# A change to a kernel

A Trainium2 kernel in Tile for eight cores. Each change is traced through the code before it is run; then its result is given, and at the end why.

## The inputs

From the reference program:

~~~python
D_MODEL = 1024
BATCH = 1
SEQ = 256
DEPTH = 1
CHUNK = 64
N_LEFT_CHUNKS = 8
BAND = (N_LEFT_CHUNKS + 1) * CHUNK
ATT_HEADS = 8
HEAD_DIM = 64
ATT_WIDTH = ATT_HEADS * HEAD_DIM
MAX_REL = 128
SGU_BLOCK = 128
SGU_GROUPS = 8
SGU_WIDTH = 512
SGU_GROUP_DIM = SGU_WIDTH // SGU_GROUPS
IN_WIDTH = 3 * ATT_WIDTH + 2 * SGU_WIDTH
N_BRANCHES = 2
N_EXPERTS = 32
TOP_K = 4
D_EXPERT = D_MODEL
SWIGLU_LIMIT = 7.0
SWIGLU_ALPHA = 1.702
EXPERT_BLOCK = 256
N_MOD = 6
EPS = 1e-6
kernel_name = "hybrid_chunk_attn_gmlp_moe_block"
_drawn_inputs = setup_float32
def setup_float32(seed: int = 0) -> dict:
    key = jax.random.key(0)
    ks = jax.random.split(key, 26)
    L, D = DEPTH, D_MODEL
    def nrm(k, shape, scale):
        return jax.random.normal(k, shape, jnp.float32) * scale
    return {
        "x": nrm(ks[0], (BATCH, SEQ, D), 1.0),
        "c": nrm(ks[1], (BATCH, D), 1.0),
        "w_ada": nrm(ks[2], (L, D, N_MOD * D), D ** -0.5),
        "b_ada": nrm(ks[3], (L, N_MOD * D), 0.02),
        "g_pre_mix": 1.0 + nrm(ks[4], (L, D), 0.05),
        "g_post_mix": 1.0 + nrm(ks[5], (L, D), 0.05),
        "w_in": nrm(ks[6], (L, D, IN_WIDTH), D ** -0.5),
        "rel_bias": nrm(ks[7], (L, ATT_HEADS, 2 * MAX_REL + 1), 0.5),
        "sgu_ln_g": 1.0 + nrm(ks[8], (L, SGU_WIDTH), 0.05),
        "sgu_ln_b": nrm(ks[9], (L, SGU_WIDTH), 0.02),
        "w_spatial": nrm(ks[10], (L, SGU_GROUPS, SGU_BLOCK, SGU_BLOCK), 0.5 * SGU_BLOCK ** -0.5),
        "b_spatial": 1.0 + nrm(ks[11], (L, SGU_GROUPS, SGU_BLOCK), 0.1),
        "w_branch_a": nrm(ks[12], (L, ATT_WIDTH, D), ATT_WIDTH ** -0.5),
        "w_branch_b": nrm(ks[13], (L, SGU_WIDTH, D), SGU_WIDTH ** -0.5),
        "w_gate": nrm(ks[14], (L, D, N_BRANCHES * D), D ** -0.5),
        "b_gate": nrm(ks[15], (L, N_BRANCHES * D), 0.02),
        "w_out": nrm(ks[16], (L, D, D), D ** -0.5),
        "g_pre_ffn": 1.0 + nrm(ks[17], (L, D), 0.05),
        "g_post_ffn": 1.0 + nrm(ks[18], (L, D), 0.05),
        "w_router": nrm(ks[19], (L, D, N_EXPERTS), D ** -0.5),
        "b_router": nrm(ks[20], (L, N_EXPERTS), 0.01),
        "w_gate_up": nrm(ks[21], (L, N_EXPERTS, D, 2 * D_EXPERT), D ** -0.5),
        "b_gate_up": nrm(ks[22], (L, N_EXPERTS, 2 * D_EXPERT), 0.02),
        "w_down": nrm(ks[23], (L, N_EXPERTS, D_EXPERT, D), D_EXPERT ** -0.5),
        "b_down": nrm(ks[24], (L, N_EXPERTS, D), 0.02),
    }
def setup_float32(seed=0):
    import zlib
    import numpy as np
    out = dict(_drawn_inputs(seed))
    spreads = {}
    factors = {'b_gate': 4.127, 'b_gate_up': 6.096, 'b_down': 8.0, 'sgu_ln_g': 3.2, 'sgu_ln_b': 3.494}
    for name, (base, spread) in spreads.items():
        noise = np.random.default_rng([zlib.crc32(name.encode()), seed]).standard_normal(out[name].shape)
        drawn = base * np.exp(spread * noise) if base else spread * noise
        out[name] = __import__('jax').numpy.asarray(drawn.astype(out[name].dtype))
    for name, factor in factors.items():
        out[name] = (out[name] * factor).astype(out[name].dtype)
    return out
def setup_inputs():
    return {k: jnp.asarray(v).astype(jnp.bfloat16) for k, v in setup_float32(0).items()}
~~~

## The kernel

This version passes the check below. Parts that the changes do not touch are left out, as marked.

~~~python
import concourse.bass as bass
import concourse.dve_ops as dve_ops
import concourse.tile as tile
from concourse import mybir
BF = mybir.dt.bfloat16
F16 = mybir.dt.float16
F32 = mybir.dt.float32
I32 = mybir.dt.int32
AF = mybir.ActivationFunctionType
ALU = mybir.AluOpType
AX = mybir.AxisListType
PE = mybir.EngineType.PE
# ... lines 13 to 19 left out
NE = 4
WBUFS = 27
R2 = 0.7071067811865476
ALPHA = 1.702
def input_shard_spec():
    return {
        "w_ada": (None, None, ALL8),
        "b_ada": (None, ALL8),
        "w_in": (None, ALL8, None),
        "rel_bias": (None, ALL8, None),
        "sgu_ln_g": (None, ALL8),
        "sgu_ln_b": (None, ALL8),
        "w_spatial": (None, ALL8, None, None),
        "b_spatial": (None, ALL8, None),
        "w_branch_a": (None, None, ALL8),
        "w_branch_b": (None, None, ALL8),
        "w_out": (None, ALL8, None),
        "w_gate_up": (None, ALL8, None, None),
        "b_gate_up": (None, ALL8, None),
        "w_down": (None, ALL8, None, None),
        "b_down": (None, ALL8, None),
    }
def kernel(tc: tile.TileContext, ins: dict, outs: list) -> None:
    nc = tc.nc
    out = outs[0]
    with (
        tc.sbuf_pool(name="const", bufs=1) as cp,
        tc.sbuf_pool(name="wts", bufs=WBUFS) as wp,
        tc.manual_schedule(engines={PE, DVE, ACT, POOL, SP}),
    ):
        _body(tc, nc, ins, out, cp, wp)
def _body(tc, nc, ins, out, cp, wp):
    work = tc.sbuf_pool(name="work", bufs=1, reuse_waits="tile")
    sp = work.__enter__()
    mm = nc.tensor.matmul
    act = nc.scalar.activation
    ts = nc.vector.tensor_scalar
    tt = nc.vector.tensor_tensor
    stt = nc.vector.scalar_tensor_tensor
    modall = cp.tile([128, 8, 6], F32, name="modall")
    w_in = cp.tile([128, 8, 5, 64], BF, name="w_in")
    statall = cp.tile([128, 8, 4], F32, name="statall")
    yall = cp.tile([128, 8, 256], F16, name="yall")
    recv1 = [cp.tile([128, 2, 512], F16, name=f"recv1_{i}") for i in range(2)]
    h2all = cp.tile([128, 2, 1024], F16, name="h2all")
    mr = cp.tile([128, 2, NE], BF, name="mr")
# ... lines 66 to 139 stand in the diff
            units.append(("g", e, fc))
            units.append(("l", e, fc))
        for dc in range(4):
            units.append(("d", e, dc))
    wtile = {}
    def load_unit(i):
        kind, e, c = units[i]
        t = wp.tile([128, 8, 256], BF, name="wu")
        if kind == "d":
            src = ins["w_down"][0, e, :, c * 256 : (c + 1) * 256]
        else:
            o = 1024 if kind == "l" else 0
            src = ins["w_gate_up"][0, e, :, o + c * 256 : o + (c + 1) * 256]
        src = src.rearrange("(k p) c -> p k c", p=128)
        for j in range(4):
            nc.sync.dma_start(out=t[:, 2 * j : 2 * j + 2, :], in_=src[:, 2 * j : 2 * j + 2, :])
        wtile[units[i]] = t
    loaded = [0]
    def load_next():
# ... lines 159 to 166 stand in the diff
    flip = cp.tile([128, 128], BF, name="flip")
    nc.gpsimd.memset(flip[:], 0.0)
    nc.gpsimd.affine_select(out=flip[:], in_=flip[:], compare_op=ALU.not_equal, fill=1.0, base=-127, pattern=[[1, 128]], channel_multiplier=1)
    umask = cp.tile([128, 128], BF, name="umask")
    nc.gpsimd.memset(umask[:], 1.0)
    nc.gpsimd.affine_select(out=umask[:], in_=umask[:], compare_op=ALU.is_gt, fill=0.0, base=0, pattern=[[1, 128]], channel_multiplier=-1)
    iota = cp.tile([128, 256], BF, name="iota")
    nc.gpsimd.iota(iota[:], pattern=[[1, 256]], base=0, channel_multiplier=0, allow_small_or_imprecise_dtypes=True)
    mhalf = cp.tile([128, 2], F32, name="mhalf")
    nc.vector.memset(mhalf[:], -0.5)
    onesb = cp.tile([128, 128], BF, name="onesb")
    nc.vector.memset(onesb[:], 1.0)
    mrow = cp.tile([1, 2, 128], BF, name="mrow")
# ... lines 180 to 182 left out
    idb = cp.tile([128, 128], BF, name="idb")
    nc.vector.tensor_copy(idb[:], idf[:])
    idh = cp.tile([128, 128], F16, name="idh")
    nc.vector.tensor_copy(idh[:], idf[:])
    gsum = cp.tile([128, 4, 32], F32, name="gsum")
    selh = cp.tile([128, 2, 2, 16], F16, name="selh")
    selv = sp.tile([32, 4, 2, 4, 32], F16, name="selv")
    tmp32 = sp.tile([128, 32], F32, name="tmp32")
    tmp16 = sp.tile([128, 16], F32, name="tmp16")
    def constants():
        nc.vector.tensor_reduce(out=tmp32[:], in_=idf[:].rearrange("p (q t) -> p t q", q=4), axis=AX.X, op=ALU.add)
        ts(gsum[:], tmp32[:].unsqueeze(1).to_broadcast([128, 4, 32]), 1.0 / 1024, None, ALU.mult)
        nc.vector.tensor_reduce(out=tmp16[:], in_=idf[:].rearrange("p (r t) -> p t r", r=8), axis=AX.X, op=ALU.add)
# ... lines 196 to 198 left out
        for hc in range(2):
            src = idh[0:32, 0:32].rearrange("m (v q h) -> m h v q", v=4, q=4)[:, hc]
            nc.vector.tensor_copy(selv[:, :, hc], src.unsqueeze(3).to_broadcast([32, 4, 4, 32]))
    with tc.collective(
        replica_groups=RG,
        shared_outs=[modall[:], w_in[:], statall[:], yall[:], h2all[:], mr[:], gr[:], outall[:]] + [r[:] for r in recv1] + [r[:] for r in recv2],
        sems=13,
    ) as cc:
        s_mod, s_win, s_stat, s_y, s_r1, s_h2, s_m, s_g, s_out = cc.sems[0:9]
        s_r2 = cc.sems[9:13]
# ... lines 209 to 214 stand in the diff
            stt(sqj[:, 1, :], x[:, 1, :], 1.0, x[:, 1, :], ALU.mult, ALU.mult, accum_out=ssx[:, 1:2])
# ... lines 216 to 235 stand in the diff
            def mod_mm(j2):
                for j in (2 * j2, 2 * j2 + 1):
                    for k in range(8):
                        mm(pm[:, j, :], lhsT=w_ada[j2][:, k, (j % 2) * 128 : (j % 2) * 128 + 128], rhs=cact[:, k, :], start=k == 0, stop=k == 7)
            def x_tr(h):
                for k in range(8):
                    nc.tensor.transpose(xt[k // 4][:, k % 4, h * 128 : (h + 1) * 128], xs[:, h, k * 128 : (k + 1) * 128], idh[:])
# ... lines 243 to 248 left out
            tt(modc[:], pm[:, :, 0], vc[:, 8:14], ALU.add)
            tt(modc[:], modc[:], pm[:, :, 1], ALU.add)
            inc = cc.remote_dma_broadcast_einops(modall[:], modc[:], remote_sem=s_mod, repeat="R p f -> S p R f")
            cc.wait_inc(s_mod, inc, acquire=[modall[:]])
            wsend = sp.tile([128, 8, 5, 64], BF, name="wsend")
            nc.vector.tensor_copy(wsend[:, :, 0:3, :], wrow[:, 0:3].rearrange("p j s c -> p s j c"))
# ... lines 255 to 273 stand in the diff
            hT = sp.tile([128, 8, 256], F16, name="hT")
            for k in range(8):
                src = xt[k // 4][:, k % 4, :]
                if k % 2 == 0:
# ... lines 278 to 292 stand in the diff
                    mm(pvz[h][:], lhsT=hT[:, k, h * 128 : (h + 1) * 128], rhs=w_in[:, k, 2:5:2, :], start=k == 0, stop=k == 7)
            ev = sp.tile([128, 2, 64], F32, name="ev")
            gv = sp.tile([128, 2, 64], F32, name="gv")
            stat = sp.tile([128, 4], F32, name="stat")
            sqv = sp.tile([128, 64], F32, name="sqv")
            v_sb = sp.tile([128, 2, 64], F16, name="v_sb")
            for h in range(2):
                act(ev[:, h, :], pvz[h][:, 1, :], AF.Erf, scale=R2)
                stt(gv[:, h, :], ev[:, h, :], 1.0, pvz[h][:, 1, :], ALU.add, ALU.mult, accum_out=stat[:, h : h + 1])
            for h in range(2):
                act(sqv[:], gv[:, h, :], AF.Square, accum_out=stat[:, 2 + h : 3 + h])
            inc = cc.remote_dma_broadcast_einops(statall[:], stat[:], remote_sem=s_stat, repeat="R p f -> S p R f")
            cc.wait_inc(s_stat, inc, acquire=[statall[:]])
            pqk = ps([128, 256])
            for k in range(8):
                mm(pqk[:], lhsT=w_in[:, k, 0:2, :], rhs=hT[:, k, :], start=k == 0, stop=k == 7)
            qT = sp.tile([64, 256], F16, name="qT")
# ... lines 310 to 320 stand in the diff
                o = sc[:, off : off + 128]
                mm(o, lhsT=hk[:, hi, :], rhs=flip[:], start=True, stop=False)
# ... lines 323 to 328 stand in the diff
            pn = sp.tile([128, 384], F16, name="pn")
            spans = ((0, 128), (128, 384))
# ... lines 331 to 352 stand in the diff
            ts(mu[:], ssum[:], 1.0 / 512, None, ALU.mult)
            var = sp.tile([128, 2], F32, name="var")
            tt(var[:], mu[:, 0:2], mu[:, 0:2], ALU.mult)
# ... lines 356 to 398 stand in the diff
            pba = ps([128, 256])
            pbb = ps([128, 256])
            for r in range(8):
                mm(pba[:], lhsT=w_br[0:64, r, :], rhs=yall[0:64, r, :], start=r == 0, stop=r == 7)
                mm(pbb[:], lhsT=w_br[64:128, r, :], rhs=yall[64:128, r, :], start=r == 0, stop=r == 7)
            ma = sp.tile([128, 256], F32, name="ma")
            mb = sp.tile([128, 256], F32, name="mb")
            tt(ma[:], gate[:, 0, :], pba[:], ALU.mult)
            tt(mb[:], gate[:, 1, :], pbb[:], ALU.mult)
            mg = sp.tile([128, 2, 8, 16], F16, name="mg")
            tok = "p (s h t) -> p s h t"
            tt(mg[:].rearrange("p h s t -> p s h t"), ma[:].rearrange(tok, s=8, h=2), mb[:].rearrange(tok, s=8, h=2), ALU.add)
            yp = [sp.tile([128, 2, 512], F16, name=f"yp{n}") for n in range(2)]
            inc = 0
            for n in range(2):
                for h in range(2):
                    py = ps([128, 512])
                    mm(py[:], lhsT=mg[:, h, :, :], rhs=w_o[:, n * 512 : (n + 1) * 512], start=True, stop=True)
                    if h == 0:
                        nc.vector.tensor_copy(yp[n][:, h, :], py[:])
                    else:
                        act(yp[n][:, h, :], py[:], AF.Identity)
                inc += cc.remote_dma_broadcast_einops(recv1[n][:], yp[n][:], remote_sem=s_r1, rearrange="R (S t) h c -> S (R t) h c")
            cc.wait_inc(s_r1, inc, acquire=[r[:] for r in recv1])
            tp2 = ps([128, 64], BF)
            nc.tensor.transpose(tp2[:], v2[:], idb[0:64, 0:64])
# ... lines 425 to 430 stand in the diff
                    mm(pyo[q * 32 : (q + 1) * 32, :], lhsT=selh[:, h, :, :], rhs=recv1[q // 2][:, h, (q % 2) * 256 : (q % 2) * 256 + 256],
                       start=h == 0, stop=h == 1, tile_position=(0, q * 32))
            t1 = sp.tile([128, 256], F32, name="t1")
            act(jk[0][:], pyo[:], AF.Square, accum_out=st4[:, 0:1])
            tt(t1[:], pyo[:], gg1[:], ALU.mult)
            stt(jk[1][:], t1[:], 2.0, xo[:], ALU.mult, ALU.mult, accum_out=st4[:, 1:2])
            act(jk[0][:], t1[:], AF.Square, accum_out=st4[:, 2:3])
            pst = ps([128, 4])
            mm(pst[:], lhsT=gsum[:].rearrange("p a b -> p (a b)"), rhs=st4[:], start=True, stop=True)
# ... lines 440 to 442 left out
            ts(r1[:], pst[:, 0:1], EPS, None, ALU.add)
            nc.gpsimd.tensor_tensor(r1[:], r1[:], mhalf[:, 0:1], ALU.pow)
            nc.vector.tensor_copy(s4[:], pst[:])
            stt(r2[:], s4[:, 2:3], r1[:], s4[:, 1:2], ALU.mult, ALU.add)
            stt(r2[:], r2[:], r1[:], s4[:, 3:4], ALU.mult, ALU.add)
            ts(r2[:], r2[:], 0.0, EPS, ALU.max, ALU.add)
            nc.gpsimd.tensor_tensor(r2[:], r2[:], mhalf[:, 0:1], ALU.pow)
            x1 = cp.tile([128, 256], F32, name="x1")
            stt(x1[:], t1[:], r1[:], xo[:], ALU.mult, ALU.add)
            h2f = sp.tile([128, 256], F32, name="h2f")
            stt(h2f[:], x1[:], r2[:], aa2[:], ALU.mult, ALU.mult)
            tt(h2f[:], h2f[:], bb2[:], ALU.add)
            h2h = sp.tile([128, 2, 256], F16, name="h2h")
            nc.vector.tensor_copy(h2h[:, 0, :], h2f[:])
            tt(h2h[:, 1, :], h2f[:], h2h[:, 0, :], ALU.subtract)
            p2 = [ps([32, 2, 256]) for _ in range(2)]
            for q in range(4):
                mm(p2[q // 2][:, q % 2, :], lhsT=idh[:, q * 32 : (q + 1) * 32], rhs=h2h[:, 0, :], start=True, stop=True)
# ... lines 461 to 472 stand in the diff
            cc.wait_inc(s_h2, inc, acquire=[h2all[:]])
# ... lines 474 to 480 stand in the diff
            msk = sp.tile([32, 32], BF, name="msk")
            ts(msk[:], pl[:], m8[:, 3:4], None, ALU.is_ge)
            inc = 0
            for h in range(2):
                inc += cc.remote_dma_broadcast_einops(mr[:, h, :], msk[h * 16 : (h + 1) * 16, :], remote_sem=s_m, rearrange="R t (S e) -> S (R t) e")
            cc.wait_inc(s_m, inc, acquire=[mr[:]])
            dl = sp.tile([32, 32], F32, name="dl")
            ts(dl[:], pl[:], m8[:, 0:1], None, ALU.subtract)
            sa = sp.tile([32, 32], F32, name="sa")
            sb = sp.tile([32, 32], F32, name="sb")
            act(sa[:], dl[:], AF.Sigmoid)
            act(sb[:], dl[:], AF.Sigmoid, scale=-1.0)
            nc.vector.reciprocal(sb[:], sb[:])
            tt(sa[:], sa[:], sb[:], ALU.mult)
            gs = sp.tile([32, 1], F32, name="gs")
            G = sp.tile([32, 32], F32, name="G")
            stt(G[:], msk[:], 1.0, sa[:], ALU.mult, ALU.mult, accum_out=gs[:])
            nc.vector.reciprocal(gs[:], gs[:])
            ts(G[:], G[:], gs[:], None, ALU.mult)
# ... lines 500 to 503 left out
            mkf = cp.tile([128, 2, NE], F32, name="mkf")
            nc.vector.tensor_copy(mkf[:], mr[:])
            pd = ps([128, 3, NE])
            mm(pd[:, 2, :], lhsT=onesb[:], rhs=mr[:, 0, :], start=True, stop=False)
            mm(pd[:, 2, :], lhsT=onesb[:], rhs=mr[:, 1, :], start=False, stop=True)
            mm(pd[:, 0, :], lhsT=umask[:], rhs=mr[:, 0, :], start=True, stop=True)
            mm(pd[:, 1, :], lhsT=umask[:], rhs=mr[:, 1, :], start=True, stop=False)
            mm(pd[:, 1, :], lhsT=onesb[:], rhs=mr[:, 0, :], start=False, stop=True)
            cnt = cp.tile([128, NE], I32, name="cnt")
            ts(cnt[:], pd[:, 2, :], 1.0, None, ALU.max)
            pos = cp.tile([128, 2, NE], F32, name="pos")
# ... lines 515 to 518 left out
            oh = mp.tile([128, NE, 2, 256], BF, name="oh")
            ohg = mp.tile([128, NE, 2, 256], BF, name="ohg")
            ohT = mp.tile([128, NE, 2, 256], BF, name="ohT")
# ... lines 522 to 526 left out
        yp2 = [mp.tile([128, 2, 256], F16, name=f"yp2_{q}") for q in range(4)]
        ysum = mp.tile([128, 2, 1024], F16, name="ysum")
        grb = mp.tile([128, 2, NE], BF, name="grb")
        grT = mp.tile([NE, 2, 128], BF, name="grT")
# ... lines 531 to 534 left out
        def registers(e):
            n = nc.values_load(cnt[0:1, e : e + 1], engines=(PE, DVE, ACT), min_val=1, max_val=256,
                               skip_runtime_bounds_check_because="a count of 256 tokens, clamped to at least 1")
            n1 = ((n - 1) >> 7) * 255 + 1
            for en in (nc.tensor, nc.vector, nc.scalar):
                a, b, c = (en.shape_register(3 * e + i) for i in range(3))
                en.move_shape([a, b, c], [[(1, n)], [(1, n), (256, 2)], [(1, n1)]])
                for i, r in enumerate((a, b, c)):
                    sr[i, e, en.engine] = r
        def dy(i, ap, e, en):
            return ap.shape_from_register(sr[i, e, en])
        def onehots(e):
            for h in range(2):
                ts(oh[:, e, h, :], iota[:], pos[:, h, e : e + 1], mkf[:, h, e : e + 1], ALU.is_equal, ALU.mult)
        def gated(e):
            for h in range(2):
                nc.gpsimd.tensor_scalar(ohg[:, e, h, :], iota[:], pos[:, h, e : e + 1], gr[:, h, e : e + 1], ALU.is_equal, ALU.mult)
        def gather(e):
            X = xg[e % 2]
            for kb in range(4):
                pg = pq.tile([128, 2, 256], F32, name="pq")
                for k2 in range(2):
                    k = kb * 2 + k2
                    for h in range(2):
                        mm(dy(0, pg[:, k2, :], e, PE), lhsT=h2all[:, h, k * 128 : (k + 1) * 128], rhs=dy(0, oh[:, e, h, :], e, PE), start=h == 0, stop=h == 1)
                if kb % 2 == 0:
                    nc.vector.tensor_copy(dy(1, X[:, kb * 2 : kb * 2 + 2, :], e, DVE), dy(1, pg[:], e, DVE))
                else:
                    act(dy(1, X[:, kb * 2 : kb * 2 + 2, :], e, ACT), dy(1, pg[:], e, ACT), AF.Identity)
        def product(e, fc):
            A, i = av[e % 2], fc % 2
            ts(dy(1, l1[i][:], e, DVE), dy(1, l1[i][:], e, DVE), 8.0 / ALPHA, -6.0 / ALPHA, ALU.min, ALU.max)
            for ft in range(2):
                nc.vector.custom_op(dve_ops.TENSOR_MUL_SAT, out=dy(0, A[:, fc * 2 + ft, :], e, DVE), in0=dy(0, g1[i][:, ft, :], e, DVE), in1=dy(0, l1[i][:, ft, :], e, DVE), s0=3e38, s1=-3e38)
        def gate_up(e):
            X = xg[e % 2]
            for fc in range(4):
                wg_, wl_ = wtile["g", e, fc], wtile["l", e, fc]
                i = fc % 2
                pg = pq.tile([128, 2, 256], F32, name="pq")
                pl_ = pq.tile([128, 2, 256], F32, name="pq")
                for ft in range(2):
                    f = fc * 2 + ft
                    for k in range(8):
                        mm(dy(0, pg[:, ft, :], e, PE), lhsT=wg_[:, k, ft * 128 : (ft + 1) * 128], rhs=dy(0, X[:, k, :], e, PE), start=k == 0, stop=k == 7)
                    ts(dy(0, g1[i][:, ft, :], e, DVE), dy(0, pg[:, ft, :], e, DVE), bgu[:, e, f : f + 1], 7.0, ALU.add, ALU.min)
                for ft in range(2):
                    f = fc * 2 + ft
                    for k in range(8):
                        mm(dy(0, pl_[:, ft, :], e, PE), lhsT=wl_[:, k, ft * 128 : (ft + 1) * 128], rhs=dy(0, X[:, k, :], e, PE), start=k == 0, stop=k == 7)
                    act(dy(0, l1[i][:, ft, :], e, ACT), dy(0, pl_[:, ft, :], e, ACT), AF.Identity, bias=bgu[:, e, 8 + f : 9 + f], scale=1.0 / ALPHA)
                    if ft == 0:
                        act(dy(1, g1[i][:], e, ACT), dy(1, g1[i][:], e, ACT), AF.Silu, scale=ALPHA)
                load_next()
                load_next()
# ... lines 590 to 592 left out
        def transposed(e):
            po = pq.tile([128, 2, 2, 128], BF, name="pq")
            for s in range(2):
                for h in range(2):
                    nc.tensor.transpose(po[:, s, h, :], ohg[:, e, h, s * 128 : (s + 1) * 128], idb[:])
            nc.vector.tensor_copy(ohT[:, e, :, :], po[:].rearrange("p s h t -> p s (h t)"))
        def acc(h, dc, last):
            if last:
                return pacc[h][dc % 2][:, 0:256]
            return pacc[h][dc // 2][:, (dc % 2) * 256 : (dc % 2) * 256 + 256]
# ... lines 603 to 609 stand in the diff
                    for h in range(2):
                        mm(acc(h, dc, last), lhsT=idh[:], rhs=ysum[:, h, c0:c1], start=True, stop=False)
                py = pq.tile([128, 2, 256], F32, name="pq")
                for f in range(8):
                    mm(py[:, 0, :], lhsT=A[:, f, 0:128], rhs=wd[:, f, :], start=f == 0, stop=f == 7)
                for f in range(8):
                    mm(dy(2, py[:, 1, :], e, PE), lhsT=A[:, f, 128:256], rhs=dy(2, wd[:, f, :], e, PE), start=f == 0, stop=f == 7)
# ... lines 617 to 626 stand in the diff
                        else:
                            act(yp2[dc][:, h, :], o, AF.Identity)
                if e == NE - 2 and dc % 2 == 1:
                    nc.vector.tensor_copy(ysum[:, 0, c0 - 256 : c1], pacc[0][dc // 2][:])
                    act(ysum[:, 1, c0 - 256 : c1], pacc[1][dc // 2][:], AF.Identity)
# ... lines 632 to 637 stand in the diff
            registers(0)
            gather(0)
            for e in range(NE):
                gated(e)
            for e in range(NE):
                if e + 1 < NE:
                    onehots(e + 1)
                gate_up(e)
                if e == 0:
                    nc.vector.tensor_copy(grb[:], gr[:])
                    pgt = pq.tile([NE, 2, 128], BF, name="pq")
                    for h in range(2):
                        nc.tensor.transpose(pgt[:, h, :], grb[:, h, :], idb[:])
                    nc.vector.tensor_copy(grT[:], pgt[:])
                    for h in range(2):
                        for d in range(2):
                            mm(pacc[h][d][:], lhsT=grT[:, h, :], rhs=bd[:, d * 512 : (d + 1) * 512], start=True, stop=False)
                transposed(e)
                if e + 1 < NE:
# ... lines 657 to 659 left out
        with tc.psum_pool(name="psl", bufs=1, reuse_waits="tile") as pz:
            pyo = pz.tile([128, 256], F32, name="pyo2")
            for q in range(4):
                for h in range(2):
                    mm(pyo[q * 32 : (q + 1) * 32, :], lhsT=selh[:, h, :, :], rhs=recv2[q][:, h, :], start=h == 0, stop=h == 1, tile_position=(0, q * 32))
# ... lines 665 to 667 left out
            pr = pz.tile([128, 1], F32, name="pr2")
            mm(pr[:], lhsT=gsum[:].rearrange("p a b -> p (a b)"), rhs=s[:], start=True, stop=True)
            r = mp.tile([128, 1], F32, name="fr")
            ts(r[:], pr[:], EPS, None, ALU.add)
            nc.gpsimd.tensor_tensor(r[:], r[:], mhalf[:, 0:1], ALU.pow)
            o = mp.tile([128, 256], F32, name="fo")
            stt(o[:], pyo[:], r[:], gg2[:], ALU.mult, ALU.mult)
            ob = mp.tile([128, 256], BF, name="fob")
            tt(ob[:], o[:], x1[:], ALU.add)
# ... lines 677 to 683 left out
~~~

## The check

Each version is built for the chip and then run in the instruction-level simulator with its race detector on. The run must end, and the outputs must be finite and agree with the reference within bounds. A version can fail by a data race, a semaphore race, a deadlock, NaN or inf, wrong values, a read of memory that it has not written, or a refusal by the build. The simulator fills memory that was never written with NaN and refuses most reads of bytes that still belong to an earlier tile. Tile gives a tile its slot at its first write; tiles of one tag take their slots in the order in which the code first writes them, while other ready work may be reordered; a deadlock over slots is found when the kernel is built. The race detector takes semaphore waits and drains, with what follows from them, as order. Queue order serves between TensorE's matmuls and transposes, except in the row-tile case below; on another engine it does not order a compute instruction's write after an earlier compute instruction's read, whatever the distance. It also counts as data races, when nothing orders them, two engines on one PSUM bank and 32-partition quadrant, reads included; two matmuls from different row tiles of one tiling mode into one bank and quadrant; and two Pool instructions in which different Q7 cores both read or both write the same 16 partitions, the cores being counted from each operand's start partition. A wait on an engine's compute instruction covers its earlier compute instructions. Most reads of SBUF or PSUM bytes last written under another tensor's name are refused, padding included.

## Change 1, to the kernel above

~~~diff
--- before.py
+++ after.py
@@ -66,74 +66,85 @@
     gr = cp.tile([128, 2, NE], F32, name="gr")
     recv2 = [cp.tile([128, 2, 256], F16, name=f"recv2_{q}") for q in range(4)]
     outall = cp.tile([128, 8, 256], BF, name="outall")
-    v1 = cp.tile([48, 128], BF, name="v1")
     vec = lambda n: ins[n].rearrange("o (k p) -> (o k) p", p=128)
+    v1 = sp.tile([22, 128], BF, name="v1")
+    vb = sp.tile([26, 128], BF, name="vb")
     x = sp.tile([128, 2, 1024], BF, name="x")
     xv = ins["x"].rearrange("o (h p) d -> p (o h) d", p=128)
     wav = ins["w_ada"].rearrange("o (k p) c -> p (o k) c", p=128)
     w_ada = [wp.tile([128, 8, 256], BF, name="wu") for _ in range(3)]
     relr = sp.tile([1, 384], BF, name="relr")
     rb = ins["rel_bias"]
-    def load_ada(j):
-        for k in (0, 4):
-            nc.sync.dma_start(out=w_ada[j][:, k : k + 4, :], in_=wav[:, k : k + 4, j * 256 : (j + 1) * 256])
+    wrow = sp.tile([128, 5, 8, 64], BF, name="wrow")
+    wsp = sp.tile([128, 128], BF, name="wsp")
+    bsp = sp.tile([1, 128], BF, name="bsp")
+    lnb = sp.tile([128, 64], BF, name="lnb")
+    lngc = sp.tile([128, 1], BF, name="lngc")
+    ext = nc.dram_tensor("relext", [1, 384], BF)
+    hk = sp.tile([128, 2, 128], BF, name="hk")
+    w_g = wp.tile([128, 8, 2, 128], BF, name="wu")
+    w_bo = wp.tile([128, 2, 1024], BF, name="wu")
+    w_br = w_bo[:, 0, :].rearrange("p (r c) -> p r c", r=8)
+    w_o = w_bo[:, 1, :]
+    xo = cp.tile([128, 256], BF, name="xo")
+    w_r = cp.tile([128, 4, 2, 32], BF, name="w_r")
+    b_r = cp.tile([1, 32], BF, name="b_r")
+    v2 = cp.tile([64, 128], BF, name="v2")
+    bd = cp.tile([NE, 1024], BF, name="bd")
+    def hankel(base_ap):
+        return bass.AP(base_ap.tensor, base_ap.offset, [[1, 128], [1, 128]])
+    def ld(out_, in_):
+        nc.sync.dma_start(out=out_, in_=in_)
+    def load_ada(j, k):
+        ld(w_ada[j][:, k : k + 4, :], wav[:, k : k + 4, j * 256 : (j + 1) * 256])
     nc.scalar.dma_start(out=v1[0:8, :], in_=vec("c"))
-    nc.sync.dma_start(out=x[:, 0, :], in_=xv[:, 0, :])
-    nc.sync.dma_start(out=x[:, 1, :], in_=xv[:, 1, :])
-    load_ada(0)
+    nc.scalar.dma_start(out=relr[:, 0:128], in_=rb[0, :, 129:257])
     nc.scalar.dma_start(out=v1[8:14, :], in_=vec("b_ada"))
     nc.scalar.dma_start(out=v1[14:22, :], in_=vec("g_pre_mix"))
-    nc.scalar.dma_start(out=v1[24:32, :], in_=vec("g_post_mix"))
-    nc.scalar.dma_start(out=v1[32:40, :], in_=vec("g_pre_ffn"))
-    nc.scalar.dma_start(out=v1[40:48, :], in_=vec("g_post_ffn"))
+    ld(x[:, 0, :], xv[:, 0, :])
+    ld(x[:, 1, :], xv[:, 1, :])
+    load_ada(0, 0)
+    load_ada(0, 4)
+    load_ada(1, 0)
+    load_ada(1, 4)
     pid = nc.sync.partition_id()
     bgv = ins["b_gate"].rearrange("o (h s p) -> (o h) s p", h=2, s=8)
-    nc.sync.dma_start(out=v1[22:24, :], in_=bgv[:, bass.ds(pid, 1), :].rearrange("h s p -> (h s) p"))
-    load_ada(1)
-    load_ada(2)
-    nc.sync.dma_start(out=relr[:, 0:128], in_=rb[0, :, 129:257])
-    wrow = sp.tile([128, 5, 8, 64], BF, name="wrow")
-    for a, b in ((0, 3), (3, 5)):
-        nc.sync.dma_start(out=wrow[:, a:b].rearrange("p j s c -> p (j s c)"), in_=ins["w_in"][0, :, a * 512 : b * 512])
-    wsp = sp.tile([128, 128], BF, name="wsp")
-    nc.sync.dma_start(out=wsp[:], in_=ins["w_spatial"].rearrange("o g t s -> (o g t) s"))
-    bsp = sp.tile([1, 128], BF, name="bsp")
-    nc.sync.dma_start(out=bsp[:], in_=ins["b_spatial"].rearrange("o g t -> (o g) t"))
-    lnb = sp.tile([128, 64], BF, name="lnb")
-    nc.sync.dma_start(out=lnb[:], in_=ins["sgu_ln_b"][:, :].to_broadcast([128, 64]))
-    lngc = sp.tile([128, 1], BF, name="lngc")
-    nc.sync.dma_start(out=lngc[64:128, :], in_=ins["sgu_ln_g"].rearrange("o (c u) -> (o c) u", u=1))
-    ext = nc.dram_tensor("relext", [1, 384], BF)
-    hk = sp.tile([128, 2, 128], BF, name="hk")
-    def hankel(base_ap):
-        return bass.AP(base_ap.tensor, base_ap.offset, [[1, 128], [1, 128]])
-    nc.sync.dma_start(out=hk[:, 0, :], in_=hankel(rb[0, :, 1:129]))
-    w_g = wp.tile([128, 8, 2, 128], BF, name="wu")
     wgv = ins["w_gate"].rearrange("o (k p) (h s c) -> p (o k) h s c", p=128, h=2, s=8)
-    nc.vector.memset(relr[:, 128:384], 0.0)
-    nc.vector.tensor_scalar(relr[:, 128:384], relr[:, 128:384], 1.0, relr[:, 127:128], ALU.mult, ALU.add)
-    nc.sync.dma_start(out=ext[:, :], in_=relr[:])
-    for h in range(2):
-        nc.sync.dma_start(out=w_g[:, :, h, :], in_=wgv[:, :, h, bass.ds(pid, 1), :].rearrange("p k s c -> p k (s c)"))
-    w_bo = wp.tile([128, 2, 1024], BF, name="wu")
-    w_br = w_bo[:, 0, :].rearrange("p (r c) -> p r c", r=8)
-    nc.sync.dma_start(out=hk[:, 1, :], in_=hankel(ext[0:1, 0:128]))
-    nc.sync.dma_start(out=w_br[0:64], in_=ins["w_branch_a"].rearrange("o (h d) c -> d (o h) c", d=64))
-    nc.sync.dma_start(out=w_br[64:128], in_=ins["w_branch_b"].rearrange("o (h d) c -> d (o h) c", d=64))
-    w_o = w_bo[:, 1, :]
-    nc.sync.dma_start(out=w_o, in_=ins["w_out"].rearrange("o k c -> (o k) c"))
-    xo = cp.tile([128, 256], BF, name="xo")
     xov = ins["x"].rearrange("o (s t) (q c) -> (o s) q t c", s=8, q=4)
-    for q in range(4):
-        nc.sync.dma_start(out=xo[q * 32 : (q + 1) * 32, :], in_=xov[bass.ds(pid, 1), q, :, :].rearrange("o t c -> (o t) c"))
-    w_r = cp.tile([128, 8, 32], BF, name="w_r")
-    nc.sync.dma_start(out=w_r[:], in_=ins["w_router"].rearrange("o (k p) e -> p (o k) e", p=128))
-    b_r = cp.tile([1, 32], BF, name="b_r")
-    nc.sync.dma_start(out=b_r[:], in_=ins["b_router"][:, :])
-    v2 = cp.tile([64, 128], BF, name="v2")
-    nc.sync.dma_start(out=v2[:], in_=ins["b_gate_up"].rearrange("o e (m p) -> (o e m) p", p=128))
-    bd = cp.tile([NE, 1024], BF, name="bd")
-    nc.sync.dma_start(out=bd[:], in_=ins["b_down"].rearrange("o e d -> (o e) d"))
+    load_ada(2, 0)
+    load_ada(2, 4)
+    ld(vb[0:2, :], bgv[:, bass.ds(pid, 1), :].rearrange("h s p -> (h s) p"))
+    ld(wrow[:, 0:3].rearrange("p j s c -> p (j s c)"), ins["w_in"][0, :, 0:1536])
+    ld(wsp[:], ins["w_spatial"].rearrange("o g t s -> (o g t) s"))
+    ld(wrow[:, 3:5].rearrange("p j s c -> p (j s c)"), ins["w_in"][0, :, 1536:2560])
+    def load_rest():
+        ld(hk[:, 0, :], hankel(rb[0, :, 1:129]))
+        ld(ext[:, :], relr[:])
+        for h in range(2):
+            for k in (0, 4):
+                ld(w_g[:, k : k + 4, h, :], wgv[:, k : k + 4, h, bass.ds(pid, 1), :].rearrange("p k s c -> p k (s c)"))
+                if h == 0 and k == 0:
+                    ld(hk[:, 1, :], hankel(ext[0:1, 0:128]))
+                    ld(lnb[:], ins["sgu_ln_b"][:, :].to_broadcast([128, 64]))
+                elif h == 0:
+                    ld(bsp[:], ins["b_spatial"].rearrange("o g t -> (o g) t"))
+                    ld(lngc[64:128, :], ins["sgu_ln_g"].rearrange("o (c u) -> (o c) u", u=1))
+                elif k == 0:
+                    ld(vb[2:10, :], vec("g_post_mix"))
+                else:
+                    ld(vb[10:18, :], vec("g_pre_ffn"))
+        ld(w_br[0:64], ins["w_branch_a"].rearrange("o (h d) c -> d (o h) c", d=64))
+        ld(vb[18:26, :], vec("g_post_ffn"))
+        ld(w_br[64:128], ins["w_branch_b"].rearrange("o (h d) c -> d (o h) c", d=64))
+        ld(w_o, ins["w_out"].rearrange("o k c -> (o k) c"))
+    late = [
+        lambda: [ld(xo[q * 32 : (q + 1) * 32, :], xov[bass.ds(pid, 1), q, :, :].rearrange("o t c -> (o t) c")) for q in range(2)],
+        lambda: [ld(xo[q * 32 : (q + 1) * 32, :], xov[bass.ds(pid, 1), q, :, :].rearrange("o t c -> (o t) c")) for q in range(2, 4)],
+        lambda: ld(w_r[:], ins["w_router"].rearrange("o (q p h) e -> p (o q) h e", q=4, h=2)),
+        lambda: ld(b_r[:], ins["b_router"][:, :]),
+        lambda: ld(v2[:], ins["b_gate_up"].rearrange("o e (m p) -> (o e m) p", p=128)),
+        lambda: ld(bd[:], ins["b_down"].rearrange("o e d -> (o e) d")),
+    ]
     units = []
     for e in range(NE):
         for fc in range(4):
@@ -159,8 +170,11 @@
         if loaded[0] < len(units):
             load_unit(loaded[0])
             loaded[0] += 1
-    for _ in range(WBUFS - 5):
-        load_next()
+    def load_first():
+        for i in range(WBUFS - 5):
+            load_next()
+            if i < len(late):
+                late[i]()
     idf = cp.tile([128, 128], F32, name="idf")
     nc.gpsimd.memset(idf[:], 0.0)
     nc.gpsimd.affine_select(out=idf[:], in_=idf[:], compare_op=ALU.not_equal, fill=1.0, base=0, pattern=[[-1, 128]], channel_multiplier=1)
@@ -209,6 +223,12 @@
         with tc.psum_pool(name="psf", bufs=8) as pp:
             def ps(shape, dt=F32):
                 return pp.tile(shape, dt, name="pf")
+            tp = ps([128, 22], BF)
+            nc.tensor.transpose(tp[:], v1[:], idb[0:22, 0:22])
+            vc = cp.tile([128, 22], F32, name="vc")
+            sc_ = sp.tile([128, 8], F32, name="sc_")
+            cf = sp.tile([128, 8], F32, name="cf")
+            cact = sp.tile([128, 8, 2], F16, name="cact")
             ssx = sp.tile([128, 2], F32, name="ssx")
             sqj = sp.tile([128, 2, 1024], BF, name="sqj")
             act(sqj[:, 0, :], x[:, 0, :], AF.Square, accum_out=ssx[:, 0:1])
@@ -216,20 +236,17 @@
             rx = sp.tile([128, 2], F32, name="rx")
             ts(rx[:], ssx[:], 1.0 / 1024, EPS, ALU.mult, ALU.add)
             nc.gpsimd.tensor_tensor(rx[:], rx[:], mhalf[:], ALU.pow)
-            tp = ps([128, 48], BF)
-            nc.tensor.transpose(tp[:], v1[:], idb[0:48, 0:48])
-            vc = cp.tile([128, 48], F32, name="vc")
             nc.vector.tensor_copy(vc[:], tp[:])
-            sc_ = sp.tile([128, 8], F32, name="sc_")
             act(sc_[:], vc[:, 0:8], AF.Sigmoid)
-            cf = sp.tile([128, 8], F32, name="cf")
-            tt(cf[:], sc_[:], vc[:, 0:8], ALU.mult)
-            cact = sp.tile([128, 8, 2], F16, name="cact")
-            nc.vector.tensor_copy(cact[:, :, 0], cf[:])
-            tt(cact[:, :, 1], cf[:], cact[:, :, 0], ALU.subtract)
             xs = sp.tile([128, 2, 1024], F16, name="xs")
             ts(xs[:, 0, :], x[:, 0, :], rx[:, 0:1], None, ALU.mult)
             act(xs[:, 1, :], x[:, 1, :], AF.Identity, scale=rx[:, 1:2])
+            tt(cf[:], sc_[:], vc[:, 0:8], ALU.mult)
+            nc.vector.tensor_copy(cact[:, :, 0], cf[:])
+            tt(cact[:, :, 1], cf[:], cact[:, :, 0], ALU.subtract)
+            ts(relr[:, 128:384], onesb[0:1, :].unsqueeze(1).to_broadcast([1, 2, 128]), relr[:, 127:128], None, ALU.mult)
+            load_rest()
+            load_first()
             constants()
             xt = [ps([128, 4, 256], F16) for _ in range(2)]
             pm = ps([128, 6, 2])
@@ -255,19 +272,6 @@
             nc.vector.tensor_copy(wsend[:, :, 3:5, :], wrow[:, 3:5].rearrange("p j s c -> p s j c"))
             inc = cc.remote_dma_broadcast_einops(w_in[:].rearrange("p r j c -> p r (j c)"), wsend[:].rearrange("p s j c -> p s (j c)"), remote_sem=s_win, rearrange="R p S f -> S p R f")
             cc.wait_inc(s_win, inc, acquire=[w_in[:]])
-            wm = sp.tile([128, 128], BF, name="wm")
-            nc.gpsimd.affine_select(out=wm[:], in_=wsp[:], compare_op=ALU.is_ge, fill=0.0, base=0, pattern=[[-1, 128]], channel_multiplier=1)
-            pw = ps([128, 128], BF)
-            nc.tensor.transpose(pw[:], wm[:], idb[:])
-            wmT = sp.tile([128, 128], F16, name="wmT")
-            nc.vector.tensor_copy(wmT[:], pw[:])
-            pq_ = ps([128, 128])
-            mm(pq_[64:128, :], lhsT=lnb[:], rhs=wmT[:], start=True, stop=False)
-            mm(pq_[64:128, :], lhsT=onesb[0:1, 0:64], rhs=bsp[:], start=False, stop=True)
-            Q = sp.tile([128, 128], F32, name="Q")
-            ts(Q[64:128, :], pq_[64:128, :], 0.5, None, ALU.mult)
-            lngh = sp.tile([128, 1], F32, name="lngh")
-            ts(lngh[64:128, :], lngc[64:128, :], 0.5, None, ALU.mult)
             mod = modall[:].rearrange("p r f -> p (r f)")
             mA = sp.tile([128, 8], F32, name="mA")
             stt(mA[:], mod[:, 8:16], 1.0, vc[:, 14:22], ALU.add, ALU.mult)
@@ -278,15 +282,6 @@
                     ts(hT[:, k, :], src, mA[:, k : k + 1], mod[:, k : k + 1], ALU.mult, ALU.add)
                 else:
                     act(hT[:, k, :], src, AF.Identity, bias=mod[:, k : k + 1], scale=mA[:, k : k + 1])
-            bco = cp.tile([128, 4, 8], F32, name="bco")
-            tt(bco[:, 0, :], mod[:, 16:24], vc[:, 24:32], ALU.mult)
-            stt(bco[:, 1, :], mod[:, 32:40], 1.0, vc[:, 32:40], ALU.add, ALU.mult)
-            nc.vector.tensor_copy(bco[:, 2, :], mod[:, 24:32])
-            tt(bco[:, 3, :], mod[:, 40:48], vc[:, 40:48], ALU.mult)
-            bcw = sp.tile([128, 2, 32], F16, name="bcw")
-            bcv = bco[:].rearrange("p a b -> p (a b)")
-            nc.vector.tensor_copy(bcw[:, 0, :], bcv)
-            tt(bcw[:, 1, :], bcv, bcw[:, 0, :], ALU.subtract)
             pvz = [ps([128, 2, 64]) for _ in range(2)]
             for h in range(2):
                 for k in range(8):
@@ -310,11 +305,10 @@
             kT = sp.tile([64, 256], F16, name="kT")
             ts(qT[:], pqk[0:64, :], 0.125, None, ALU.mult)
             act(kT[:], pqk[64:128, :], AF.Identity)
-            pu = ps([128, 256])
-            for k in range(8):
-                mm(pu[64:128, :], lhsT=w_in[:, k, 3, :], rhs=hT[:, k, :], start=k == 0, stop=k == 7)
-            eu = sp.tile([128, 256], F32, name="eu")
-            act(eu[64:128, :], pu[64:128, :], AF.Erf, scale=R2)
+            for h in range(2):
+                act(v_sb[:, h, :], pvz[h][:, 0, :], AF.Identity)
+            wm = sp.tile([128, 128], BF, name="wm")
+            nc.gpsimd.affine_select(out=wm[:], in_=wsp[:], compare_op=ALU.is_ge, fill=0.0, base=0, pattern=[[-1, 128]], channel_multiplier=1)
             sc = ps([128, 384])
             blocks = ((0, 0, 0, 0, True), (128, 1, 0, 1, False), (256, 1, 1, 0, True))
             for off, qt, kt, hi, diag in blocks:
@@ -323,6 +317,17 @@
                 if diag:
                     mm(o, lhsT=mrow[:, 0, :], rhs=mrow[:, 1, :], start=False, stop=False)
                 mm(o, lhsT=qT[:, qt * 128 : (qt + 1) * 128], rhs=kT[:, kt * 128 : (kt + 1) * 128], start=False, stop=True)
+            pw = ps([128, 128], BF)
+            nc.tensor.transpose(pw[:], wm[:], idb[:])
+            wmT = sp.tile([128, 128], F16, name="wmT")
+            nc.vector.tensor_copy(wmT[:], pw[:])
+            pu = ps([128, 256])
+            for k in range(8):
+                mm(pu[64:128, :], lhsT=w_in[:, k, 3, :], rhs=hT[:, k, :], start=k == 0, stop=k == 7)
+            pq_ = ps([128, 128])
+            mm(pq_[64:128, :], lhsT=lnb[:], rhs=wmT[:], start=True, stop=False)
+            mm(pq_[64:128, :], lhsT=onesb[0:1, 0:64], rhs=bsp[:], start=False, stop=True)
+            eu = sp.tile([128, 256], F32, name="eu")
             nmx = sp.tile([128, 2], F32, name="nmx")
             sme = sp.tile([128, 2], F32, name="sme")
             pe_ = sp.tile([128, 384], F32, name="pe_")
@@ -331,22 +336,7 @@
             for i, (a, b) in enumerate(spans):
                 nc.vector.tensor_reduce(out=nmx[:, i : i + 1], in_=sc[:, a:b], axis=AX.X, op=ALU.max, negate=True)
                 act(pe_[:, a:b], sc[:, a:b], AF.Exp, bias=nmx[:, i : i + 1], accum_out=sme[:, i : i + 1])
-            gu = sp.tile([128, 256], F32, name="gu")
-            stt(gu[64:128, :], eu[64:128, :], 1.0, pu[64:128, :], ALU.add, ALU.mult)
-            for i, (a, b) in enumerate(spans):
-                nc.vector.reciprocal(sme[:, i : i + 1], sme[:, i : i + 1])
-                ts(pn[:, a:b], pe_[:, a:b], sme[:, i : i + 1], None, ALU.mult)
-            gate = sp.tile([128, 2, 256], F32, name="gate")
-            pgs = []
-            for i in range(2):
-                pg = ps([128, 256])
-                for k in range(8):
-                    mm(pg[:], lhsT=w_g[:, k, i, :], rhs=hT[:, k, :], start=k == 0, stop=k == 7)
-                pgs.append(pg)
-            pt = ps([128, 3, 128], F16)
-            for i in range(3):
-                nc.tensor.transpose(pt[:, i, :], pn[:, i * 128 : (i + 1) * 128], idh[:])
-            v_copy = [nc.scalar.activation(v_sb[:, h, :], pvz[h][:, 0, :], AF.Identity) for h in range(2)]
+            act(eu[64:128, :], pu[64:128, :], AF.Erf, scale=R2)
             ssum = sp.tile([128, 4], F32, name="ssum")
             nc.vector.tensor_reduce(out=ssum[:], in_=statall[:].rearrange("p r s -> p s r"), axis=AX.X, op=ALU.add)
             mu = sp.tile([128, 4], F32, name="mu")
@@ -356,43 +346,57 @@
             stt(var[:], mu[:, 2:4], 4 * EPS, var[:], ALU.add, ALU.subtract)
             rstd = sp.tile([128, 2], F32, name="rstd")
             nc.gpsimd.tensor_tensor(rstd[:], var[:], mhalf[:], ALU.pow)
+            Q = sp.tile([128, 128], F32, name="Q")
+            lngh = sp.tile([128, 1], F32, name="lngh")
+            for i, (a, b) in enumerate(spans):
+                nc.vector.reciprocal(sme[:, i : i + 1], sme[:, i : i + 1])
+                ts(pn[:, a:b], pe_[:, a:b], sme[:, i : i + 1], None, ALU.mult)
+            vnh = sp.tile([128, 2, 64], F16, name="vnh")
+            for h in range(2):
+                ts(vnh[:, h, :], gv[:, h, :], mu[:, h : h + 1], rstd[:, h : h + 1], ALU.subtract, ALU.mult)
+            ts(Q[64:128, :], pq_[64:128, :], 0.5, None, ALU.mult)
+            ts(lngh[64:128, :], lngc[64:128, :], 0.5, None, ALU.mult)
+            gu = sp.tile([128, 256], F32, name="gu")
+            pt = ps([128, 3, 128], F16)
+            for i in range(3):
+                nc.tensor.transpose(pt[:, i, :], pn[:, i * 128 : (i + 1) * 128], idh[:])
             pts = sp.tile([128, 3, 128], F16, name="pts")
-            nc.vector.tensor_copy(pts[:], pt[:])
-            vnh = sp.tile([128, 2, 64], F16, name="vnh")
-            for h in range(2):
-                ts(vnh[:, h, :], gv[:, h, :], mu[:, h : h + 1], rstd[:, h : h + 1], ALU.subtract, ALU.mult)
+            act(pts[:], pt[:], AF.Identity)
+            stt(gu[64:128, :], eu[64:128, :], 1.0, pu[64:128, :], ALU.add, ALU.mult)
+            psg = ps([128, 256])
+            for h in range(2):
+                mm(psg[64:128, h * 128 : (h + 1) * 128], lhsT=vnh[:, h, :], rhs=wmT[:], start=True, stop=True)
             yT = sp.tile([128, 256], F16, name="yT")
             pya = ps([64, 256])
             mm(pya[:, 0:128], lhsT=v_sb[:, 0, :], rhs=pts[:, 0, :], start=True, stop=True)
             mm(pya[:, 128:256], lhsT=v_sb[:, 0, :], rhs=pts[:, 1, :], start=True, stop=False)
             mm(pya[:, 128:256], lhsT=v_sb[:, 1, :], rhs=pts[:, 2, :], start=False, stop=True)
-            act(yT[0:64, :], pya[:], AF.Identity)
-            psg = ps([128, 256])
-            for h in range(2):
-                mm(psg[64:128, h * 128 : (h + 1) * 128], lhsT=vnh[:, h, :], rhs=wmT[:], start=True, stop=True)
             sg = sp.tile([128, 2, 128], F32, name="sg")
             stt(sg[64:128, :, :], psg[64:128, :].rearrange("p (h t) -> p h t", h=2), lngh[64:128, :],
                 Q[64:128, :].unsqueeze(1).to_broadcast([64, 2, 128]), ALU.mult, ALU.add)
             tt(yT[64:128, :], sg[64:128, :, :].rearrange("p h t -> p (h t)"), gu[64:128, :], ALU.mult)
+            act(yT[0:64, :], pya[:], AF.Identity)
             inc = cc.remote_dma_broadcast_einops(yall[:], yT[:], remote_sem=s_y, repeat="R p f -> S p R f")
             cc.wait_inc(s_y, inc, acquire=[yall[:]])
+            tpb = ps([128, 26], BF)
+            nc.tensor.transpose(tpb[:], vb[:], idb[0:26, 0:26])
+            vcb = cp.tile([128, 26], F32, name="vcb")
+            nc.vector.tensor_copy(vcb[:], tpb[:])
+            bco = cp.tile([128, 4, 8], F32, name="bco")
+            tt(bco[:, 0, :], mod[:, 16:24], vcb[:, 2:10], ALU.mult)
+            stt(bco[:, 1, :], mod[:, 32:40], 1.0, vcb[:, 10:18], ALU.add, ALU.mult)
+            nc.vector.tensor_copy(bco[:, 2, :], mod[:, 24:32])
+            tt(bco[:, 3, :], mod[:, 40:48], vcb[:, 18:26], ALU.mult)
+            bcw = sp.tile([128, 2, 32], F16, name="bcw")
+            bcv = bco[:].rearrange("p a b -> p (a b)")
+            nc.vector.tensor_copy(bcw[:, 0, :], bcv)
+            tt(bcw[:, 1, :], bcv, bcw[:, 0, :], ALU.subtract)
+            gate = sp.tile([128, 2, 256], F32, name="gate")
             for i in range(2):
-                act(gate[:, i, :], pgs[i][:], AF.Sigmoid, bias=vc[:, 22 + i : 23 + i])
-            prt = ps([32, 2, 128], F16)
-            for i in range(2):
-                nc.tensor.transpose(prt[:, i, :], bcw[:, i, :], idh[:])
-            brw = sp.tile([32, 2, 128], F16, name="brw")
-            nc.vector.tensor_copy(brw[:], prt[:])
-            rows = []
-            for v in range(4):
-                pr = ps([128, 2, 128])
-                for hc in range(2):
-                    for i in range(2):
-                        mm(pr[:, hc, :], lhsT=selv[:, v, hc, :, :], rhs=brw[:, i, :], start=i == 0, stop=i == 1)
-                rt = cp.tile([128, 256], F32, name=f"row{v}")
-                act(rt[:], pr[:].rearrange("p a b -> p (a b)"), AF.Identity)
-                rows.append(rt)
-            gg1, aa2, bb2, gg2 = rows
+                pg = ps([128, 256])
+                for k in range(8):
+                    mm(pg[:], lhsT=w_g[:, k, i, :], rhs=hT[:, k, :], start=k == 0, stop=k == 7)
+                act(gate[:, i, :], pg[:], AF.Sigmoid, bias=vcb[:, i : i + 1])
             st4 = sp.tile([128, 4], F32, name="st4")
             jk = [sp.tile([128, 256], BF, name=f"jk{i}") for i in range(2)]
             act(jk[0][:], xo[:], AF.Square, accum_out=st4[:, 3:4])
@@ -425,6 +429,21 @@
             bgu = cp.tile([128, NE, 16], F32, name="bgu")
             nc.vector.tensor_copy(bgu[:], tp2[:].rearrange("p (e m) -> p e m", e=NE))
             ts(bgu[:, :, 8:16], bgu[:, :, 8:16], 1.0, 1.0 / ALPHA, ALU.add, ALU.mult)
+            prt = ps([32, 2, 128], F16)
+            for i in range(2):
+                nc.tensor.transpose(prt[:, i, :], bcw[:, i, :], idh[:])
+            brw = sp.tile([32, 2, 128], F16, name="brw")
+            nc.vector.tensor_copy(brw[:], prt[:])
+            rows = []
+            for v in range(4):
+                pr = ps([128, 2, 128])
+                for hc in range(2):
+                    for i in range(2):
+                        mm(pr[:, hc, :], lhsT=selv[:, v, hc, :, :], rhs=brw[:, i, :], start=i == 0, stop=i == 1)
+                rt = cp.tile([128, 256], F32, name=f"row{v}")
+                act(rt[:], pr[:].rearrange("p a b -> p (a b)"), AF.Identity)
+                rows.append(rt)
+            gg1, aa2, bb2, gg2 = rows
             pyo = ps([128, 256])
             for q in range(4):
                 for h in range(2):
@@ -461,12 +480,12 @@
             ph = ps([128, 2, 2, 128], F16)
             for i in range(2):
                 for hc in range(2):
-                    nc.tensor.transpose(ph[:, i, hc, :], h2h[:, i, hc * 128 : (hc + 1) * 128], idh[:])
+                    nc.tensor.transpose(ph[:, i, hc, :], h2h[:, i, hc::2], idh[:])
             h2s = sp.tile([32, 4, 256], F16, name="h2s")
             act(h2s[:, 0:2, :], p2[0][:], AF.Identity)
             h2T = sp.tile([128, 2, 2, 128], F16, name="h2T")
             nc.vector.tensor_copy(h2T[:], ph[:])
-            nc.vector.tensor_copy(h2s[:, 2:4, :], p2[1][:])
+            act(h2s[:, 2:4, :], p2[1][:], AF.Identity)
             inc = 0
             for h in range(2):
                 inc += cc.remote_dma_broadcast_einops(h2all[:, h, :], h2s[h * 16 : (h + 1) * 16, :, :].rearrange("t q c -> t (q c)"), remote_sem=s_h2, repeat="R t c -> S (R t) c")
@@ -474,7 +493,7 @@
             pl = ps([32, 32])
             for k in range(8):
                 for i in range(2):
-                    mm(pl[:], lhsT=h2T[:, i, k % 2, (k // 2) * 32 : (k // 2) * 32 + 32], rhs=w_r[:, k, :], start=k == 0 and i == 0, stop=False)
+                    mm(pl[:], lhsT=h2T[:, i, k % 2, (k // 2) * 32 : (k // 2) * 32 + 32], rhs=w_r[:, k // 2, k % 2, :], start=k == 0 and i == 0, stop=False)
             mm(pl[:], lhsT=onesb[0:1, 0:32], rhs=b_r[:], start=False, stop=True)
             m8 = sp.tile([32, 8], F32, name="m8")
             nc.vector.max(m8[:], pl[:])
@@ -603,7 +622,7 @@
         def down(e):
             A, y = av[e % 2], yk[e % 2]
             last = e == NE - 1
-            for dc in range(4):
+            def product_d(dc):
                 wd = wtile["d", e, dc]
                 c0, c1 = dc * 256, (dc + 1) * 256
                 if last:
@@ -617,10 +636,12 @@
                 load_next()
                 nc.vector.tensor_copy(y[:, 0, c0:c1], py[:, 0, :])
                 act(dy(2, y[:, 1, c0:c1], e, ACT), dy(2, py[:, 1, :], e, ACT), AF.Identity)
+            def combine(dc):
+                c0, c1 = dc * 256, (dc + 1) * 256
                 for h in range(2):
                     o = acc(h, dc, last)
-                    mm(dy(2, o, e, PE), lhsT=ohT[:, e, 1, h * 128 : (h + 1) * 128], rhs=dy(2, y[:, 1, c0:c1], e, PE), start=False, stop=False)
-                    mm(o, lhsT=ohT[:, e, 0, h * 128 : (h + 1) * 128], rhs=y[:, 0, c0:c1], start=False, stop=last or (e == NE - 2 and dc % 2 == 1))
+                    mm(o, lhsT=ohT[:, e, 0, h * 128 : (h + 1) * 128], rhs=y[:, 0, c0:c1], start=False, stop=False)
+                    mm(dy(2, o, e, PE), lhsT=ohT[:, e, 1, h * 128 : (h + 1) * 128], rhs=dy(2, y[:, 1, c0:c1], e, PE), start=False, stop=last or (e == NE - 2 and dc % 2 == 1))
                     if last:
                         if h == 0:
                             nc.vector.tensor_copy(yp2[dc][:, h, :], o)
@@ -632,6 +653,14 @@
                 if last:
                     inc = cc.remote_dma_broadcast_einops(recv2[dc][:], yp2[dc][:], remote_sem=s_r2[dc], rearrange="R (S t) h c -> S (R t) h c")
                     cc.wait_inc(s_r2[dc], inc, acquire=[recv2[dc][:]])
+            for dc in range(4):
+                product_d(dc)
+                if last:
+                    combine(dc)
+                elif dc > 0:
+                    combine(dc - 1)
+            if not last:
+                combine(3)
         with tc.psum_pool(name="psacc", bufs=1, reuse_waits="tile") as pa_, tc.psum_pool(name="pse", bufs=4, reuse_waits="tile") as pq:
             pacc = [[pa_.tile([128, 512], F32, name=f"pacc{h}{d}") for d in range(2)] for h in range(2)]
             onehots(0)
~~~

### Trace

1. Hunks in order.
- Loads: `v1` shrinks to `[22,128]` and moves to `sp`. New `vb` `[26,128]`; `w_r` becomes `[128,4,2,32]`; most DMAs move into `load_rest` and `late`.
- `load_first` wraps the 22 early unit loads.
- `tp` and the `vc` setup move up; `relr[:, 128:384]` is filled by a new `ts`; `load_rest()` and `load_first()` are called there.
- The spatial block (`wm`, `pw`, `pq_`, `Q`, `lngh`) and `bco`/`bcw` move down; `v_sb` copies move up; `pu` follows `sc`.
- The softmax, gate and branch sections are reordered; `pts` moves to ACT; `tpb`/`vcb` are new.
- `prt` and the rows move after `bgu`.
- The router transpose reads `hc::2`; one `h2s` copy moves to ACT; the `pl` operand is re-indexed.
- `down` splits into `product_d` and `combine`, with the two combine matmuls swapped.

2. Are all rows of `v1` and `vb` written before the transposes? `v1` gets 0:8, 8:14 and 14:22, which are all 22 rows. `vb` gets 0:2 (gate bias), 2:10, 10:18 and 18:26, which are all 26. The readers follow: `vc[:, 0:8]`, `8:14` and `14:22` lie within 22 columns, and `vcb` uses 0:2, 2:10, 10:18 and 18:26 with the matching vectors. The transposes use `idb[0:22, 0:22]` and `idb[0:26, 0:26]`; both counts are even with unit step, so the paired half-word writes that the Trainium skill's PSUM page describes for 2-byte transposes stay aligned. `idb` is written above the collective. This is complete.

3. Does `relr` keep its value? The old form was 0*1 plus `relr[127]`; the new one is `onesb * relr[127]`, exact in bf16. The load of 0:128 goes out on ACT ahead of the `ts`, and `ld(ext[:, :], relr[:])` is created after the `ts`, inside `load_rest`. So no read precedes its writer in the code, and Tile supplies the waits. The scalar is a bf16 `[1,1]` pointer; the Vector engine page says such an operand may be read at its own dtype. One oddity remains: the output is `[1,256]` and the input `[1,2,128]`. Both hold 256 elements per partition, so the streams agree. Whether the builder compares dimension lists is not settled by any printed line; elsewhere the code rearranges to equal shapes. This stays as a residual risk of refusal.

4. `ext` is written, then one `w_g` piece is queued, then `hankel(ext[0:1, 0:128])` reads elements 0 to 254 of 384. Queue position does not order this read after that write, so the edge must come from Tile's tracking of the tensor `ext`. The AP keeps `base_ap.tensor`, so the dependency is on the same name. Issue distance plays no part; the read is in range and after the write.

5. Do the `wu` slots still come out? First writes: `w_ada` 0 to 2, then `w_g`, `w_bo` in `load_rest`, then 22 units: 5+22=27, equal to `WBUFS`. `load_first` therefore waits for nothing. The first later `load_next` loads unit 22, tile 27, needing `w_ada[0]`, which `mod_mm` finished with. By unit 27 the slot is unit 0's, and five units have been used by then. In `down` it is one load per unit used, as the split keeps `load_next` in `product_d`. No cycle is formed. The SP queue meets only one wait on computation in `load_rest`, the DVE `ts`, and that `ts` depends on an ACT-queue DMA and a memset.

6. Can one wait for a reader queued later? Before `pba`, `pu` is read: `eu` and `gu` precede the yT send. `pq_` is read too: the `Q` line precedes `pt`. Before the four `py`, `pt`, `psg`, `pya` and `tpb` are all read. Before `tp2` and `prt`, the two `pg` are read by the sigmoids; before the four `pr`, `pba`, `pbb` and two `py` are read; before `pyo` and `pst`, the other two; before `p2`, `tp2` and `prt`; before `ph`, a `pr`. Every release is earlier on its queue. Lines 243 to 248 are not printed, but they stand before these in any case.

7. Queue cycles in the middle section: PE does `sc` (needs qT from DVE, kT from ACT), `pw` (needs POOL `wm`), `pu`, `pq_`, `pt` (needs `pn`), `psg` (needs `vnh`), `pya` (needs `pts`). DVE does qT, the `wmT` copy after `pw`, maxima, `ssum` through `var`, reciprocals, `pn`, `vnh`, `Q`, `gu`, `sg`. POOL `rstd` comes between `var` and `vnh`. ACT does kT, `v_sb`, Exp, Erf, `pts`, yT. Each need points backward. `yT` halves are on separate partitions.

8. Router indices: `"o (q p h) e -> p (o q) h e"` puts row q*256+2p+h at `w_r[p,q,h]`. `h2h[:, i, hc::2]` transposed puts column 2p+hc on partition p, token columns q*32..q*32+31. For k=0: hc=0, q=0; k=3: hc=1, q=1; k=7: hc=1, q=3, against `w_r[:, k // 2, k % 2, :]`. All pairs match and cover 1024 rows once. The stepped read is a free-dimension step; the output `ph` is dense.

9. `down`, e=0: `product_d(0)`; `product_d(1)`, `combine(0)`; `product_d(2)`, `combine(1)`; `product_d(3)`, `combine(2)`; `combine(3)`. Columns 0:256 of y are written by `product_d(0)` before `combine(0)`. `py` is evacuated by DVE and ACT without any combine, so four `pq` slots suffice. `combine` defines its own `c0`, `c1` and does not use `wd`.
At e=NE-2, `ysum` for 0:512 is copied inside `combine(1)`, after both halves of `pacc[h][0]`; 512:1024 inside `combine(3)`.
At the last e, each `product_d(dc)` opens `pacc[h][dc % 2]` with `start=True` and `combine(dc)` follows directly, so the bank clear hits no open group; dc=2 reuses dc=0's bank after its `yp2` copy.

10. Does the swap damage accumulation? Both matmuls have start False; the bank's bits were set by the bias or `ysum` matmul over the columns used. Additions commute within rounding. `stop` now sits on a matmul that may be one column wide; the PSUM page says `last_mm` has no observable effect. In the unchanged scheme, dc=0 columns at e=NE-2 are read without their own stop.

11. `v_copy` is dropped; no printed line uses it. `gg1` to `gg2` are set before `t1`. `gate` uses `vcb` after its copy. `bco` reads only `mod` and `vcb`.

12. No race, cycle, wrong index or unwritten read was found. The riskiest new access is the `ts` on `relr[:, 128:384]`: its order is closed by `ld(ext[:, :], relr[:])` standing after it in `load_rest`, and only its unequal shapes leave a chance of refusal. The forecast is a pass.

Verdict before the run: it passes the check (chance of passing: 73 in 100).

### Result

The version passed the check.

## Why change 1 passed

A near version read memory that it had not written, or went out of bounds:

~~~text
concourse.bass_interp.WorkerFailure: Worker process crashed during simulation: 1 (exit code 1), 2 (exit code 1), 3 (exit code 1), 4 (exit code 1), 5 (exit code 1), 6 (exit code 1), 7 (exit code 1), 8 (exit code 1)
Worker 1 raised RuntimeError: Attempt to read data for sbuf tensor relr_125 (id: 26) accessed memory that's partially uninitialized
(The other workers' errors are in this exception's `raised`, and on stderr.)
~~~

From that version to this one (the hunks that bear on the fault; one other is left out):

~~~diff
--- before.py
+++ after.py
@@ -118,23 +118,24 @@
     ld(wsp[:], ins["w_spatial"].rearrange("o g t s -> (o g t) s"))
     ld(wrow[:, 3:5].rearrange("p j s c -> p (j s c)"), ins["w_in"][0, :, 1536:2560])
-    ld(hk[:, 0, :], hankel(rb[0, :, 1:129]))
-    ld(ext[:, :], relr[:])
-    for h in range(2):
-        for k in (0, 4):
-            ld(w_g[:, k : k + 4, h, :], wgv[:, k : k + 4, h, bass.ds(pid, 1), :].rearrange("p k s c -> p k (s c)"))
-            if h == 0 and k == 0:
-                ld(hk[:, 1, :], hankel(ext[0:1, 0:128]))
-                ld(lnb[:], ins["sgu_ln_b"][:, :].to_broadcast([128, 64]))
-            elif h == 0:
-                ld(bsp[:], ins["b_spatial"].rearrange("o g t -> (o g) t"))
-                ld(lngc[64:128, :], ins["sgu_ln_g"].rearrange("o (c u) -> (o c) u", u=1))
-            elif k == 0:
-                ld(vb[2:10, :], vec("g_post_mix"))
-            else:
-                ld(vb[10:18, :], vec("g_pre_ffn"))
-    ld(w_br[0:64], ins["w_branch_a"].rearrange("o (h d) c -> d (o h) c", d=64))
-    ld(vb[18:26, :], vec("g_post_ffn"))
-    ld(w_br[64:128], ins["w_branch_b"].rearrange("o (h d) c -> d (o h) c", d=64))
-    ld(w_o, ins["w_out"].rearrange("o k c -> (o k) c"))
+    def load_rest():
+        ld(hk[:, 0, :], hankel(rb[0, :, 1:129]))
+        ld(ext[:, :], relr[:])
+        for h in range(2):
+            for k in (0, 4):
+                ld(w_g[:, k : k + 4, h, :], wgv[:, k : k + 4, h, bass.ds(pid, 1), :].rearrange("p k s c -> p k (s c)"))
+                if h == 0 and k == 0:
+                    ld(hk[:, 1, :], hankel(ext[0:1, 0:128]))
+                    ld(lnb[:], ins["sgu_ln_b"][:, :].to_broadcast([128, 64]))
+                elif h == 0:
+                    ld(bsp[:], ins["b_spatial"].rearrange("o g t -> (o g) t"))
+                    ld(lngc[64:128, :], ins["sgu_ln_g"].rearrange("o (c u) -> (o c) u", u=1))
+                elif k == 0:
+                    ld(vb[2:10, :], vec("g_post_mix"))
+                else:
+                    ld(vb[10:18, :], vec("g_pre_ffn"))
+        ld(w_br[0:64], ins["w_branch_a"].rearrange("o (h d) c -> d (o h) c", d=64))
+        ld(vb[18:26, :], vec("g_post_ffn"))
+        ld(w_br[64:128], ins["w_branch_b"].rearrange("o (h d) c -> d (o h) c", d=64))
+        ld(w_o, ins["w_out"].rearrange("o k c -> (o k) c"))
     late = [
         lambda: [ld(xo[q * 32 : (q + 1) * 32, :], xov[bass.ds(pid, 1), q, :, :].rearrange("o t c -> (o t) c")) for q in range(2)],
@@ -244,4 +246,6 @@
             tt(cact[:, :, 1], cf[:], cact[:, :, 0], ALU.subtract)
             ts(relr[:, 128:384], onesb[0:1, :].unsqueeze(1).to_broadcast([1, 2, 128]), relr[:, 127:128], None, ALU.mult)
+            load_rest()
+            load_first()
             constants()
             xt = [ps([128, 4, 256], F16) for _ in range(2)]
~~~

The place most easily broken is the `ext` store, `ld(ext[:, :], relr[:])`. It reads all 384 elements of `relr`. The early ACT load writes only `relr[:, 0:128]`; elements 128:384 come from `ts(relr[:, 128:384], onesb[0:1, :]...)`, which now stands far below, after the `cact` lines.

In the near version that store stood among the early loads, ahead of the `ts` in the code. Its message, "sbuf tensor relr_125 ... partially uninitialized", fits: 256 of 384 elements had no writer yet. The message names the tensor but not the reading instruction; of the printed readers of `relr` only the store fits, as every other takes only the loaded element 127.

This version puts the store inside `load_rest`, whose call follows the `ts`. The deciding rule: Tile derives read-after-write order from the accesses already traced, so a reader placed before its writer gets no wait for it. This follows from Tile's tracking and the two placements together with the message; no skill page is needed.

The original kernel was protected by its memset and `nc.vector.tensor_scalar(relr[:, 128:384]...` standing before `nc.sync.dma_start(out=ext[:, :], in_=relr[:])`. The later read, `hankel(ext[0:1, 0:128])`, reaches elements 0 to 254 of `ext` and stays behind the store in the code. What the near version would give on a chip is not run.

The trace in hindsight. The forecast was right. Step 3 decided it: `ld(ext[:, :], relr[:])` is created after the `ts`; step 12 named that `ts` as the riskiest new access and this store as what closes its order. One false count: step 5, "five units have been used by then". By the printed calls unit 27 is loaded after `fc` 2 of expert 0, when units 0 to 5, six, have been used; its conclusion stands. Step 6's early order of `xt` and `pm` rests on the left-out lines 243 to 248. Step 3's open doubt is settled: the build took a `[1, 256]` output with a `[1, 2, 128]` input. The trace named no other fault.

To carry over. When loads are moved or wrapped in functions, check for each DMA that stores an on-chip tile that the writers of every element it reads, the computed tail included, stand earlier in the code than the call that issues it.
